# A change to a kernel

A Trainium2 kernel in Tile for eight cores. Each change is traced through the code before it is run; then its result is given, and at the end why.

## The inputs

From the reference program:

~~~python
D_MODEL = 1024
BATCH = 1
SEQ = 512
DEPTH = 2
GRID_W = 64
CTX_LEN = 256
HEAD_DIM = 64
MIX_WIDTH = 1024
N_MOD = 9
FFN_HIDDEN = 2816
NORM_EPS = 1e-6
FOURIER_GROUPS = 4
FOURIER_WIDTH = FOURIER_GROUPS * HEAD_DIM
GLA_HEADS = 6
GLA_DK = 64
GLA_DV = 128
GLA_GATE_RANK = 16
GLA_TAU = 16.0
GLA_CHUNK = 64
CONV_GROUPS = 4
CONV_WIDTH = CONV_GROUPS * HEAD_DIM
CONV_TAPS = 3
DIFF_HEADS = 6
DIFF_DV = 2 * HEAD_DIM
Q_BLOCK = 128
ROPE_THETA = 10000.0
ROPE_AXIS_DIM = HEAD_DIM // 2
N_EVEN = (DEPTH + 1) // 2
N_ODD = DEPTH // 2
EVEN_SPLITS = (FOURIER_WIDTH, GLA_HEADS * GLA_DK, GLA_HEADS * GLA_DK, GLA_HEADS * GLA_DV, GLA_HEADS * GLA_DV, GLA_GATE_RANK, GLA_GATE_RANK)
EVEN_IN = sum(EVEN_SPLITS)
ODD_SPLITS = (CONV_WIDTH, CONV_WIDTH, CONV_WIDTH, DIFF_HEADS * 2 * HEAD_DIM, DIFF_HEADS * 2 * HEAD_DIM, DIFF_HEADS * DIFF_DV)
ODD_IN = sum(ODD_SPLITS)
kernel_name = 'hybrid_fnet_gla_shortconv_diffattn_prefix_dit'
~~~

The reference program's inputs, by name, type and shape, before any split over the cores:

~~~text
x: bfloat16 [1, 512, 1024]
c: bfloat16 [1, 1024]
ctx: bfloat16 [1, 256, 1024]
c_ctx: bfloat16 [1024]
ada_w: bfloat16 [2, 1024, 9216]
ada_b: bfloat16 [2, 9216]
norm_ffn1: bfloat16 [2, 1024]
norm_mix: bfloat16 [2, 1024]
norm_ffn2: bfloat16 [2, 1024]
ffn1_w_in: bfloat16 [2, 1024, 5632]
ffn1_w_out: bfloat16 [2, 2816, 1024]
ffn2_w_in: bfloat16 [2, 1024, 5632]
ffn2_w_out: bfloat16 [2, 2816, 1024]
mix_w_out: bfloat16 [2, 1024, 1024]
even_w_in: bfloat16 [1, 1024, 2592]
gla_gate_w: bfloat16 [1, 2, 16, 384]
gla_gate_b: bfloat16 [1, 2, 384]
gla_norm: bfloat16 [1, 128]
odd_w_in: bfloat16 [1, 1024, 3072]
conv_w: bfloat16 [1, 3, 256]
conv_b: bfloat16 [1, 256]
lambda_q1: bfloat16 [1, 64]
lambda_k1: bfloat16 [1, 64]
lambda_q2: bfloat16 [1, 64]
lambda_k2: bfloat16 [1, 64]
diff_norm: bfloat16 [1, 128]
final_norm: bfloat16 [1024]
~~~

## The kernel

This version passes the check below. Parts that the changes do not touch are left out, as marked.

~~~python
import math
import numpy as np
import ml_dtypes
import concourse.bass as bass
from concourse import mybir
from concourse.kernels.custom_comms import mesh
BF = mybir.dt.bfloat16
F32 = mybir.dt.float32
I32 = mybir.dt.int32
ACT = mybir.ActivationFunctionType
OP = mybir.AluOpType
AX = mybir.AxisListType
D = 1024
KT = 8
# ... lines 15 to 20 stand in the diff
def input_shard_spec():
    r8 = ("core_a", "core_b", "hbm")
    return {
        "ffn1_w_out": (None, r8, None),
        "ffn2_w_out": (None, r8, None),
    }
def _bf(a):
    return np.ascontiguousarray(a).astype(ml_dtypes.bfloat16)
def _tables():
    t = {}
    half = np.zeros((2, 128, 128), np.float64)
    d = np.arange(64)
    for hf in range(2):
        dd = np.arange(32 * hf, 32 * hf + 32)
        ang = 2 * np.pi * np.outer(d, dd) / 64.0
        half[hf, 0:64, 0:32] = np.cos(ang) / 8.0
        half[hf, 0:64, 32:64] = -np.sin(ang) / 8.0
    t["fd"] = _bf(half[:, :, 0:64])
    for n in (256, 512):
        k = np.arange(n)
        ang = 2 * np.pi * (np.outer(k, k) % n) / n
        s = 1.0 / math.sqrt(n)
        cs = np.stack([np.cos(ang) * s, np.sin(ang) * s], axis=1)
# ... lines 44 to 49 left out
    t["ident"] = _bf(np.eye(128))
    perm = np.zeros((128, 128))
    for m in range(128):
        p = m + 16 if (m % 32) < 16 else m - 16
        perm[p, m] = 1.0
    t["perm"] = _bf(perm)
# ... lines 56 to 63 left out
        a = pos * inv[dl % 16]
        cos[p] = np.cos(a)
        sin[p] = np.sin(a) * (-1.0 if (dl % 32) < 16 else 1.0)
    t["rope"] = _bf(np.stack([cos, sin], axis=1))
    sm = np.ones((128, 256), np.float32)
    sm[:, ::64] = 0.0
    t["smask"] = sm
    act = np.zeros((8, 128, 1), np.float32)
    act[0:6] = 1.0
    t["live"] = act
# ... lines 74 to 79 stand in the diff
        if tok == "(":
            cur = []
        elif tok == ")":
            groups.append(cur)
            cur = None
        elif cur is not None:
            cur.append(tok)
        else:
            groups.append([tok])
    return groups
def _rearranged(shape, pattern, sizes):
# ... lines 91 to 100 left out
    for g in _parse(right):
# ... lines 102 to 104 left out
        out.append(prod)
# ... lines 106 to 108 left out
class Lazy:
    def __init__(self, tile, ops, view):
        self.tile, self.ops, self.view = tile, ops, view
# ... lines 112 to 117 left out
    def __getitem__(self, key):
        return Lazy(self.tile, self.ops + [("__getitem__", (key,), {})], self.view[key])
    def rearrange(self, pattern, **sizes):
        shape = _rearranged(self.view.shape, pattern, sizes)
        return Lazy(self.tile, self.ops + [("rearrange", (pattern,), sizes)], _flat(shape))
    def unsqueeze(self, i):
        return Lazy(self.tile, self.ops + [("unsqueeze", (i,), {})], np.expand_dims(self.view, i))
    def to_broadcast(self, shape):
        return Lazy(self.tile, self.ops + [("to_broadcast", (list(shape),), {})], _flat(shape))
    def bitcast(self, dt):
        return Lazy(self.tile, self.ops + [("bitcast", (dt,), {})], self.view)
    def get(self):
        x = self.tile.real
        for name, a, k in self.ops:
            x = getattr(x, name)(*a, **k)
        return x
class Virtual:
    count = 0
    def __init__(self, pool, shape, dt, tag, name, cap, psum, indep):
        self.pool, self.shape, self.dt, self.tag, self.name, self.cap = pool, shape, dt, tag, name, cap
        self.psum, self.indep = psum, indep
        self.real = None
        self.writers, self.readers, self.base = [], [], []
        self.users = 0
        self.slot = None
        Virtual.count += 1
        self.idx = Virtual.count
# ... lines 145 to 161 stand in the diff
        for t in reads:
            deps.update(t.writers)
            deps.update(t.base)
        for t in writes:
            deps.update(t.base)
            if t.indep and not barrier:
                if t.readers:
                    t.base = t.readers + t.writers
                    deps.update(t.base)
                    t.readers, t.writers = [], []
            else:
                deps.update(t.readers)
                deps.update(t.writers)
        for t in writes:
            if t.indep and not barrier:
                t.writers = t.writers + [op]
            elif barrier:
                t.base, t.writers, t.readers = [op], [], []
            else:
                t.base, t.writers, t.readers = [], [op], []
        for t in reads - writes:
            t.readers = t.readers + [op]
        deps.discard(op)
        op.deps = deps
        op.succ = []
        op.tiles = reads | writes
        for t in op.tiles:
            t.users += 1
        self.ops.append(op)
        return op
    def hold(self, tile):
        op = self.ops[-1]
        op.tiles.add(tile)
        tile.users += 1
    def run(self, shared, sems):
        ops = self.ops
        for op in ops:
            for d in op.deps:
                d.succ.append(op)
            op.nd = len(op.deps)
            op.ready = 0.0
        for op in reversed(ops):
            op.prio = -op.idx
            if op.setup and op.succ:
                op.prio = max(x.prio for x in op.succ)
        free = {"PE": 0.0, "DVE": 0.0, "ACT": 0.0, "POOL": 0.0, "SP": 0.0}
        dma_free = 0.0
        ready = {e: [] for e in free}
# ... lines 210 to 212 left out
        for op in ops:
            for t in sorted(op.tiles, key=lambda t: t.idx):
                if t not in left:
                    queue.setdefault(t.tag, []).append(t)
                left[t] = t.users
            if op.nd == 0:
                ready[op.eng].append(op)
        last_end = {}
        table = None
        order = []
        while len(order) < len(ops):
            best = None
            for e, lst in ready.items():
                cand = []
                for op in lst:
                    t0 = max(free[e], op.ready)
                    if e == "SP":
                        t0 = max(t0, dma_free - LOAD_AHEAD)
                    ok = True
                    for t in op.tiles:
                        if t.slot is None:
                            if (t.cap == 1 or t.tag == "ada") and queue[t.tag][0] is not t:
                                ok = False
                                break
                            sl = slots.setdefault(t.tag, {i: 0.0 for i in range(t.cap)})
                            if not sl:
                                ok = False
                                break
                            t0 = max(t0, min(sl.values()))
                    if ok:
                        switch = TABLE_NS if op.table and op.table != table else 0.0
                        cand.append((t0, op, t0 + switch))
# ... lines 245 to 251 stand in the diff
                live = {t.name: (t.tag, left[t]) for t in left if t.slot is not None and left[t]}
                raise RuntimeError("schedule stuck at %d of %d: %s" % (len(order), len(ops), live))
            t0, op, _ = best
            e = op.eng
            if op.table:
                if op.table != table:
                    op.hold += TABLE_NS
                table = op.table
            ready[e].remove(op)
            for t in op.tiles:
                if t.slot is None:
                    sl = slots[t.tag]
                    t.slot = min(sl, key=lambda i: (sl[i], i))
                    del sl[t.slot]
                    queue[t.tag].remove(t)
            op.start = t0
            free[e] = t0 + op.hold
            if op.dma:
                s = max(t0 + op.hold, dma_free)
                dma_free = s + op.dma
                op.end = dma_free + op.lat
            else:
                op.end = t0 + op.hold + op.lat
            for t in op.tiles:
                left[t] -= 1
                last_end[t] = max(last_end.get(t, 0.0), op.end)
                if left[t] == 0:
                    slots[t.tag][t.slot] = last_end[t]
            for x in op.succ:
                x.nd -= 1
                x.ready = max(x.ready, op.end)
                if x.nd == 0:
                    ready[x.eng].append(x)
            order.append(op)
        order.sort(key=lambda o: (o.start, o.idx))
        self.order = order
        self.emit_all(order, shared, sems)
    def place(self, t):
        if t.real is None:
            t.real = t.pool.tile(t.shape, t.dt, name=t.name, tag="%s_%d" % (t.tag, t.slot), bufs=1)
    def emit_all(self, order, shared, sems):
        eng = mybir.EngineType
# ... lines 294 to 297 left out
        with (
            tc.manual_schedule(engines={eng.PE, eng.DVE, eng.Activation, eng.Pool, eng.SP}),
            tc.collective(replica_groups=GROUPS, shared_outs=[t.real[:] for t in shared], sems=sems) as cc,
        ):
            self.cc = cc
            for op in order:
                for t in op.tiles:
                    self.place(t)
                ins = op.emit()
                op.ins = ins
                if op.eng == "SP" and op.start > 4000.0 and ins is not None:
                    prev = [o for o in done if o.end <= op.start + 100.0]
                    if prev:
                        last = max(prev, key=lambda o: o.end)
                        tc.add_manual_dep(
                            ins.ins,
                            last.ins.ins.name,
# ... lines 315 to 317 left out
                if op.eng in ("PE", "DVE", "ACT") and ins is not None:
                    done.append(op)
                    if len(done) > 120:
                        done.pop(0)
class Sym:
    def __init__(self, fn):
        self.fn, self.value = fn, None
    def get(self):
        if self.value is None:
# ... lines 327 to 339 left out
def ds(sym, n):
    return slice(sym, sym + n) if isinstance(sym, int) else Ds(sym, n)
class Dram:
    def __init__(self, ap, ops=()):
        self.ap, self.ops = ap, tuple(ops)
    def __getitem__(self, key):
        return Dram(self.ap, self.ops + (("k", key),))
    def rearrange(self, pattern, **sizes):
        return Dram(self.ap, self.ops + (("r", pattern, sizes),))
    def get(self):
        x = self.ap
        for o in self.ops:
            if o[0] == "k":
                key = o[1] if isinstance(o[1], tuple) else (o[1],)
# ... lines 354 to 361 left out
TABLES = {ACT.Silu: "silu", ACT.Softplus: "softplus", ACT.Exp: "exp"}
TABLE_NS = 1283.0
class Engine:
    def __init__(self, plan, name, obj):
        self.plan, self.name, self.obj = plan, name, obj
    def __getattr__(self, method):
        def call(*a, **k):
# ... lines 369 to 373 left out
            ins = [x for x in list(a) + list(k.values()) if isinstance(x, Lazy) and not any(x is w for w in writes)]
# ... lines 375 to 377 left out
            if self.name == "DVE":
                hold, lat = n * 1.042 + 66 + 15 * scalars, 150
                if method == "tensor_tensor_scan":
                    hold += n * 1.042
                if method == "memset":
                    hold, lat = n * 0.6 + 8, 120
            elif self.name == "ACT":
                hold, lat = n * 0.833 + (51 if psum_in else 93) + 93 * scalars, 190
                if "accum_out" in k:
                    hold += 93
            else:
                rate = {"memset": 0.89, "tensor_scalar": 2.5}.get(method, 1.45)
                hold, lat = n * rate + (10 if method == "memset" else 254), 120
            obj = self.obj
            def emit():
                return getattr(obj, method)(*[_val(x) for x in a], **{q: _val(x) for q, x in k.items()})
            return self.plan.add(
# ... lines 395 to 401 left out
                setup=self.name == "POOL" and method == "tensor_copy",
                table=TABLES.get(a[2]) if method == "activation" else None,
            )
        return call
class Tensor:
    def __init__(self, plan, obj):
        self.plan, self.obj = plan, obj
        self.last, self.calls = None, None
    def _rec(self, out, n, reads, call):
        plan = self.plan
# ... lines 412 to 427 left out
        def emit():
# ... lines 429 to 432 left out
        self.last = plan.add("PE", emit, cost, 200.0, reads, [out.tile])
    def matmul(self, out, lhsT, rhs, start, stop):
        self._rec(
            out,
            rhs.size,
            [lhsT, rhs],
            lambda: self.obj.matmul(out.get(), lhsT=lhsT.get(), rhs=rhs.get(), start=start, stop=stop),
        )
# ... lines 441 to 455 left out
        self.name, self.base, self.ctx = name, base, ctx
        self.cond = 1 if ctx else 0
def kernel(tc, ins, outs):
    plan = Plan(tc)
    nc = Recorder(plan, tc.nc)
    out = outs[0]
    ins = {k: Dram(v) for k, v in ins.items()}
# ... lines 463 to 465 left out
    with tc.sbuf_pool(name="per", bufs=1) as per, tc.psum_pool(name="psp", bufs=1) as psp:
        def P(name, shape, dt=BF, tag=None):
            return Virtual(per, shape, dt, tag or name, name, 1, False, True)
        def W(name, shape, dt=BF, bufs=2):
            return Virtual(per, shape, dt, name, name, bufs, False, True)
        def T1(name, shape, dt=F32):
            return Virtual(per, shape, dt, "t1", name, 6, False, True)
        def G(i, dt=F32):
            return Virtual(per, [128, 256], dt, "g%d" % i, "g%d" % i, 2, False, True)
        def bank(shape=(128, 512), dt=F32, name="ps"):
            return Virtual(psp, list(shape), dt, "ps", name, 5, True, True)
        def small(n=512, dt=F32):
            return bank((128, n), dt)
        def quick(shape, dt=F32, name="pq"):
            return Virtual(psp, list(shape), dt, "pq", name, 3, True, True)
        def ld(out, in_):
# ... lines 482 to 485 left out
            dma = nbytes / 330.0 * (2.0 if shape[-1] * size < 512 else 1.0)
            reads = [in_.tile] if isinstance(in_, Lazy) else []
            writes = [out.tile] if isinstance(out, Lazy) else []
            plan.add(
# ... lines 490 to 495 left out
                dma=max(dma, 60.0),
            )
        def ldk(dst, src, lo, n, parts=2):
# ... lines 499 to 505 left out
        ident = P("ident", [128, 128])
# ... lines 507 to 547 left out
        for i, nm in enumerate(("lambda_q1", "lambda_k1", "lambda_q2", "lambda_k2")):
            ld(out=rows[97 + i : 98 + i, 0:64], in_=ins[nm][:, :])
        ones_bf = P("ones_bf", [128, 128])
        nc.vector.memset(ones_bf[:], 1.0 / D)
        ones_v = P("ones_v", [128, 128])
        nc.vector.memset(ones_v[:], 1.0 / 128)
        ident_f = P("ident_f", [128, 128], F32)
        nc.vector.tensor_copy(ident_f[:], ident[:])
        ones_f = P("ones_f", [128, 128], F32)
        nc.vector.memset(ones_f[:], 1.0)
        ffn_w = {}
        def load_ffn(l, which):
            nm = "ffn%d" % which
# ... lines 561 to 608 left out
        ft256 = P("ft256", [128, 2, 2, 256])
# ... lines 610 to 629 left out
        ow = ins["odd_w_in"]
# ... lines 631 to 635 left out
        perm = P("perm", [128, 128])
        ld(out=perm[:], in_=tabs["perm"][:, :])
        rope = P("rope", [128, 2, 512])
        ld(out=rope[:], in_=tabs["rope"][:, :, :])
        load_mix(1)
        load_ffn(1, 2)
        cols = P("cols", [128, 128], F32)
        csil = P("csil", [128, 2, KT])
        crow = quick([128, 16], BF, "crow")
        nc.tensor.transpose(crow[:], rowc[:], ident[0:16, 0:16])
# ... lines 646 to 649 left out
        nc.tensor.transpose(rowsq[:], rowe[:], ident[0:32, 0:32])
        nc.vector.tensor_copy(colse[:], rowsq[:])
        def exchange(dst, src, **pattern):
            sem = count[0]
            count[0] += 1
            def emit():
                cc = plan.cc
                d = dst.get()
                inc = cc.remote_dma_broadcast_einops(d, src.get(), remote_sem=cc.sems[sem], **pattern)
                cc.wait_inc(cc.sems[sem], inc, acquire=[d])
            plan.add(
                "POOL",
                emit,
# ... lines 663 to 665 left out
                [dst.tile],
                dma=dst.size * (2 if dst.tile.dt == BF else 4) * 128 / 360.0,
            )
        def allgather(dst, src):
            exchange(dst, src, repeat="R p f -> S p R f")
        modt = {}
        def make_mod(key, wt, nblk, src, bcol):
            ps = small()
            for t, b0, n in wt:
                nc.tensor.last = None
                for b in range(n):
                    o = 2 * (b0 + b)
                    for kt in range(KT):
                        nc.tensor.matmul(
                            ps[:, o : o + 2],
                            lhsT=t[:, kt, b * 128 : (b + 1) * 128],
                            rhs=csil[:, :, kt],
                            start=kt == 0,
                            stop=kt == KT - 1,
                        )
            snd = P("ms_" + key, [128, nblk * 2], F32)
            nc.vector.tensor_tensor(
                snd[:].rearrange("p (b c) -> p b c", c=2),
                ps[:, 0 : 2 * nblk].rearrange("p (b c) -> p b c", c=2),
                src[:, bcol : bcol + nblk].unsqueeze(2).to_broadcast([128, nblk, 2]),
                OP.add,
            )
            dst = P("mod_" + key, [128, 8, nblk * 2], F32)
            shared.append(dst)
            allgather(dst[:], snd[:])
            modt[key] = dst
# ... lines 697 to 706 left out
        gain_col = {"1": (colse, 16), "m": (colsm, 16), "2": (cols, 48)}
        amul = {}
        def make_amul(l, w):
            a = P("am%d%s" % (l, w), [128, KT, 2], F32)
            gsrc, g0 = gain_col[w]
            g0 += 8 * l
            nc.vector.scalar_tensor_tensor(
                a[:],
                mod(l, "sc" + w),
                1.0,
                gsrc[:, g0 : g0 + 8].unsqueeze(2).to_broadcast([128, KT, 2]),
                OP.add,
                OP.mult,
            )
# ... lines 721 to 738 stand in the diff
        def row_rstd(c):
# ... lines 740 to 747 stand in the diff
        def norm_gather(c, l, w):
            a = amul[l, w]
            ha = T1("ha" + c.name, [128, KT, 32])
            nc.vector.tensor_tensor(
                ha[:], h[c.name][:], a[:, :, c.cond : c.cond + 1].to_broadcast([128, KT, 32]), OP.mult
            )
            r = row_rstd(c)
            hn = T1("hn" + c.name, [128, KT, 32])
            nc.vector.tensor_tensor(hn[:], ha[:], bc8(r[:]), OP.mult)
            xn = W("xn" + c.name, [128, KT, 32], bufs=1)
            sh = mod(l, "sh" + w)
            nc.vector.tensor_tensor(
                xn[:], hn[:], sh[:, :, c.cond : c.cond + 1].to_broadcast([128, KT, 32]), OP.add
# ... lines 761 to 763 left out
        def reduce_add(c, part, l, gname, scale, dense=False):
            rx = rxs[c.name]
            exchange(
                rx[:], part[:].rearrange("p s k t -> p s (k t)"), rearrange="R p S f -> S p R f"
            )
            if dense:
                ps = T1("dl", [128, 256])
                for q in range(2):
                    hs = slice(128 * q, 128 * q + 128)
                    nc.vector.tensor_reduce(ps[:, hs], rx[:, :, hs].rearrange("p r f -> p f r"), AX.X, OP.add)
            else:
                ps = quick([128, 256])
                for r in range(8):
                    nc.tensor.matmul(ps[:], lhsT=ident[:], rhs=rx[:, r, :], start=r == 0, stop=r == 7)
            g = mod(l, gname)
            dg = T1("dg" + c.name, [128, KT, 32])
            nc.vector.tensor_tensor(
                dg[:],
                ps[:].rearrange("p (k t) -> p k t", k=KT),
                g[:, :, c.cond : c.cond + 1].to_broadcast([128, KT, 32]),
                OP.mult,
            )
            nc.vector.scalar_tensor_tensor(h[c.name][:], dg[:], scale, h[c.name][:], OP.mult, OP.add)
        def evac_part(c, part, ps, i, heavy=False):
            src = ps[:].rearrange("p (f s t) -> p s f t", f=2, s=8)
            dst = part[:, :, 2 * i : 2 * i + 2, :]
            if i % 2 == 0 or heavy:
                nc.scalar.activation(dst, src, ACT.Copy)
            else:
                nc.vector.tensor_copy(dst, src)
        def rhs_of(c, kt):
            return xg[c.name][:, :, kt, :]
        def v3(ap):
            return ap.rearrange("p (r t) -> p r t", t=32)
        def ffn_in(c, l, which):
            wi, wo = ffn_w[l, which]
            acts = []
            for j in range(3):
                m = min(128, FH - 128 * j)
                ps = bank()
                for gu in range(2):
                    nc.tensor.last = None
                    for kt in range(KT):
                        nc.tensor.matmul(
                            v3(ps[0:m, gu * 256 : gu * 256 + 256]),
                            lhsT=wi[:, kt, gu * FH + 128 * j : gu * FH + 128 * j + m],
                            rhs=rhs_of(c, kt),
                            start=kt == 0,
                            stop=kt == KT - 1,
                        )
                th = W("th", [128, 256], F32, bufs=4)
                nc.scalar.activation(th[0:m, :], ps[0:m, 0:256], ACT.Silu)
                act = W("act", [128, 256], bufs=6)
                nc.vector.tensor_tensor(act[0:m, :], th[0:m, :], ps[0:m, 256:512], OP.mult)
                acts.append(act)
# ... lines 819 to 821 left out
        def ffn_out(c, l, which, acts):
            wi, wo = ffn_w[l, which]
            part = W("part" + c.name, [128, 8, KT, 32], bufs=1)
            for i in range(4):
                ps = bank()
# ... lines 827 to 837 left out
                evac_part(c, part, ps, i, heavy=i != 2)
            return part
        def out_proj(c, l, yf, yg):
            wm = mixw[l]
            part = W("part" + c.name, [128, 8, KT, 32], bufs=1)
# ... lines 843 to 860 left out
        for c in order:
# ... lines 862 to 866 left out
                    if op.eng == "SP" and any(t.name in ("wo01", "rowm", "rows", "ada", "live", "we") for t in op.tiles):
# ... lines 868 to 870 left out
            for kt in range(KT):
                part = xg[c.name][:, :, kt, :]
                mul, add = amul[0, "1"][:, kt, c.cond : c.cond + 1], sh[:, kt, c.cond : c.cond + 1]
# ... lines 874 to 877 left out
        for c in order:
# ... lines 879 to 885 left out
            part = ffn_out(c, 0, 1, acts)
# ... lines 887 to 908 left out
        kvL = P("kvL", [128, 8, 128], F32)
# ... lines 910 to 922 left out
        def even_in(c):
# ... lines 924 to 934 left out
            qk = W("qk", [128, 512])
# ... lines 936 to 970 left out
            for dr in range(2):
                sl = slice(64 * dr, 64 * dr + 64)
                (nc.vector if dr else nc.gpsimd).tensor_tensor(
                    qdz[n][sl, :, dr, :],
                    qk[sl, 0:256].rearrange("p (t i) -> p t i", t=2),
                    ep[sl, :].rearrange("p (t i) -> p t i", t=2),
                    OP.mult,
                )
            kd = W("kd", [128, 256])
            nc.vector.tensor_tensor(kd[:], qk[:, 256:512], en[:], OP.mult)
            pk = quick([128, 2, 128], BF, "pk")
            for t in range(2):
                nc.tensor.transpose(pk[:, t, :], kd[:, t * 128 : (t + 1) * 128], ident[:])
            kdt = W("kdt", [128, 2, 128])
            nc.scalar.activation(kdt[:], pk[:], ACT.Copy)
            pa = small()
# ... lines 987 to 995 left out
            nc.vector.tensor_tensor(
                am[:],
                pa[:].rearrange("p (t f) -> p t f", t=2),
                amask[:].rearrange("p d i -> p (d i)").unsqueeze(1).to_broadcast([128, 2, 256]),
                OP.mult,
            )
            attm[n] = am
            pkv = small()
# ... lines 1004 to 1012 left out
            nc.scalar.activation(kvt[0:64, f0 : f0 + 4, :], pv4[0:64, :, :], ACT.Copy)
            nc.scalar.activation(kvt[64:128, b0 : b0 + 4, :], pv4[64:128, ::-1, :], ACT.Copy)
            pu = small(128)
# ... lines 1016 to 1025 left out
        def scan_step(kvt, dect, ssbt, j):
            px, pd = state
            if px is None:
                state[:] = kvt[:, j, :], dect[:, j : j + 1]
                return
            nc.scalar.activation(ssbt[:, j, :], px, ACT.Copy, scale=pd)
            xt = W("xs", [128, 128], F32, bufs=3)
            nc.vector.scalar_tensor_tensor(xt[:], px, pd, kvt[:, j, :], OP.mult, OP.add)
            state[:] = xt[:], dect[:, j : j + 1]
        def gla_out(c):
            n = c.name
            po = small(256)
            f0 = steps[n][2]
            ssbt, last = (ssbC, 3) if c.ctx else (ssbL, 7 - f0)
            for t in range(2):
                base = t * 128
                for dr in range(2):
                    nc.tensor.matmul(
                        po[:, base : base + 128],
# ... lines 1045 to 1049 left out
                for hf in range(2):
                    for dr in range(2):
                        nc.tensor.matmul(
                            po[:, base + 64 * hf : base + 64 * hf + 64],
                            lhsT=ssbt[:, (last - 2 * t - hf) if dr else (2 * t + hf + f0), :],
                            rhs=qdz[n][:, t, dr, 64 * hf : 64 * hf + 64],
                            start=False,
                            stop=hf == 1 and dr == 1,
                        )
            return head_norm(c, po, ggain[:, 0:1], sr[n], "g")
        def head_norm(c, po, gcol, gate, tg):
            n = c.name
# ... lines 1062 to 1070 stand in the diff
            y = W("yg" + n, [128, 256], bufs=1)
            raw = G(0)
            if gate is None:
                nc.vector.tensor_scalar(raw[:], po[:], gcol, None, OP.mult)
            else:
                nc.vector.scalar_tensor_tensor(raw[:], po[:], gcol, gate[:], OP.mult, OP.mult)
            dg = G(1)
            rb = quick([128, 256])
            for t in range(2):
                nc.vector.tensor_scalar(dg[:, 128 * t : 128 * t + 128], ident_f[:], r[:, t : t + 1], None, OP.mult)
            nc.tensor.matmul(rb[:], lhsT=ones_f[:], rhs=dg[:], start=True, stop=True)
            nc.vector.tensor_tensor(y[:], raw[:], rb[:], OP.mult)
            return y
        def fourier(tiles, table, n):
            pf = small()
            T = len(tiles)
            for i, (cn, t) in enumerate(tiles):
                for s in range(2):
                    nc.tensor.matmul(
                        pf[:, 0:n],
                        lhsT=uv[cn][:, t, s, :],
                        rhs=table[:, i, s, :],
# ... lines 1093 to 1096 left out
            nc.scalar.activation(y[:], pf[:, 0:n], ACT.Copy)
            return y
        C, A, B = order
        even_in(C)
        for i in range(4):
            scan_step(kvC, decC, ssbC, i)
        even_in(A)
        even_in(B)
        for i in range(8):
            scan_step(kvL, decL, ssbL, i)
        yf = {}
        for c in (A, C, B):
            yg = gla_out(c)
            if c.ctx:
                yfc = fourier([("C", 0), ("C", 1)], ft256, 256)[:]
            else:
                if not yf:
                    yf["L"] = fourier([("A", 0), ("A", 1), ("B", 0), ("B", 1)], ft512, 512)
                yfc = yf["L"][:, c.base : c.base + 256]
            part = out_proj(c, 0, yfc, yg[:])
            reduce_add(c, part, 0, "gm", 1.0)
            norm_gather(c, 0, "2")
# ... lines 1119 to 1129 stand in the diff
        lam_init = 0.8 - 0.6 * math.exp(-0.3)
        lp = P("lp", [128, 2], F32)
        nc.vector.tensor_tensor(lp[:], cols[:, 97:101:2], cols[:, 98:101:2], OP.mult)
        pl = small(2)
        nc.tensor.matmul(pl[:], lhsT=ones_f[:], rhs=lp[:], start=True, stop=True)
        le = P("le", [128, 2], F32)
        nc.scalar.activation(le[:], pl[:], ACT.Exp)
        nlam = P("nlam", [128, 1], F32)
        nc.vector.tensor_tensor(nlam[:], le[:, 1:2], le[:, 0:1], OP.subtract)
# ... lines 1139 to 1145 stand in the diff
        u = P("convu", [32, 514], F32, tag="ft256")
        nc.gpsimd.memset(u[:], 0.0)
        zb = P("convzb", [32, 512], F32, tag="ft512")
        yconv = P("yconv", [128, 512], tag="vmA")
        nc.gpsimd.memset(yconv[:], 0.0)
        def odd_v(c, kt0):
            pvt = quick([128, 256])
            odd_proj(pvt, 0, c, 2)
            pv = tok_major(c, pvt)
            nc.scalar.activation(
                vall[:, kt0 : kt0 + 2, :], pv[:].rearrange("p (t v) -> p t v", t=2), ACT.Copy
            )
        def odd_proj(ps, off, c, m):
            for kt in range(KT):
                nc.tensor.matmul(
                    v3(ps[:, off : off + 256]),
                    lhsT=wod[:, kt, m * 128 : (m + 1) * 128],
                    rhs=rhs_of(c, kt),
# ... lines 1164 to 1274 stand in the diff
                    nc.scalar.activation(at[:, 3 * kh : 3 * kh + 3, :], pt[:], ACT.Copy)
                for k in range(6):
                    nc.tensor.matmul(
                        po[:, t * 128 : (t + 1) * 128],
                        lhsT=vall[:, k, :],
                        rhs=at[:, k, :],
                        start=k == 0,
# ... lines 1282 to 1299 stand in the diff
            )
            r = row_rstd(c)
            yb = W("xn" + c.name, [128, 2, 4, 32], bufs=1)
            nc.vector.tensor_tensor(
                yb[:].rearrange("p h q t -> p q h t"),
                hg[:].rearrange("p (q h) t -> p q h t", h=2),
                r[:].unsqueeze(1).unsqueeze(1).to_broadcast([128, 4, 2, 32]),
                OP.mult,
            )
            pt = quick([128, 2, 128], BF, "fin")
            for hh in range(2):
                nc.tensor.transpose(pt[:, hh, :], yb[:, hh, :, :].rearrange("p q t -> p (q t)"), ident[:])
            yr = W("yr", [128, 2, 128])
            nc.scalar.activation(yr[:], pt[:], ACT.Copy)
            yg = xg[c.name][:].rearrange("p r k t -> p r (k t)")
            allgather(yg, yr[:].rearrange("p h f -> p (h f)"))
            ov = out[0, c.base : c.base + 256, :].rearrange("(r t) (q f) -> q t r f", t=32, q=4)
            for q in range(4):
                ld(out=ov[q], in_=yg[32 * q : 32 * q + 32, :, :])
        plan.run(shared, count[0])
~~~

## The check

Each version is built for the chip and then run in the instruction-level simulator with its race detector on. The run must end, and the outputs must be finite and agree with the reference within bounds. A version can fail by a data race, a semaphore race, a deadlock, NaN or inf, wrong values, a read of memory that it has not written, or a refusal by the build. The simulator fills memory that was never written with NaN and refuses most reads of bytes that still belong to an earlier tile. Tile gives a tile its slot at its first write; tiles of one tag take their slots in the order in which the code first writes them, while other ready work may be reordered; a deadlock over slots is found when the kernel is built.

## Change 1, to the kernel above

~~~diff
--- before.py
+++ after.py
@@ -15,6 +15,9 @@
 FFN = 2816
 FH = FFN // 8
 EPS = 1e-6
+RS_LEAD = math.sqrt(0.375518181)
+RS_MID = -1.25213251 / RS_LEAD
+RS_END = 1.87661453
 GROUPS = [list(range(8))]
 ROPE_THETA = 10000.0
 M9 = ("sh1", "sc1", "g1", "shm", "scm", "gm", "sh2", "sc2", "g2")
@@ -74,6 +77,8 @@
     return t
 PE_NS = 1.0 / 1.95
 LOAD_AHEAD = 700.0
+PATIENCE = {"PE": 0, "DVE": 0, "ACT": 0, "POOL": 0.0, "SP": 0.0}
+PATIENCE_NS = 400
 def _parse(side):
     groups, cur, depth = [], None, 0
     for tok in side.replace("(", " ( ").replace(")", " ) ").split():
@@ -145,17 +150,19 @@
     def __getitem__(self, key):
         return Lazy(self, [("__getitem__", (key,), {})], _flat(self.shape)[key])
 class Op:
-    __slots__ = ("eng", "emit", "hold", "lat", "deps", "succ", "tiles", "prio", "start", "end", "dma", "ins", "idx", "nd", "ready", "setup", "table")
+    __slots__ = ("eng", "emit", "hold", "lat", "deps", "succ", "tiles", "prio", "start", "end", "dma", "ins", "idx", "nd", "ready", "setup", "table", "crit")
 class Plan:
     def __init__(self, tc):
         self.tc, self.nc = tc, tc.nc
         self.ops = []
+        self.crit = False
     def add(self, eng, emit, hold, lat, reads, writes, dma=0.0, barrier=False, setup=False, table=None):
         op = Op()
         op.eng, op.emit, op.hold, op.lat, op.dma = eng, emit, hold, lat, dma
         op.idx = len(self.ops)
         op.ins = None
         op.table = table
+        op.crit = self.crit
         op.setup = eng == "SP" or barrier or setup
         deps = set()
         reads, writes = set(reads), set(writes)
@@ -245,7 +252,9 @@
                 if not cand:
                     continue
                 tmin = min(x[2] for x in cand)
-                pick = min((x for x in cand if x[2] <= tmin + 1.0), key=lambda x: (-x[1].prio, x[1].idx))
+                first = min((x for x in cand if x[2] <= tmin + 1.0), key=lambda x: (-x[1].prio, x[1].idx))
+                slack = max(1.0, min(PATIENCE[e] * first[1].hold, PATIENCE_NS))
+                pick = min((x for x in cand if x[2] <= tmin + 1.0 or (x[1].crit and x[2] <= tmin + slack)), key=lambda x: (-x[1].prio, x[1].idx))
                 if best is None or pick[0] < best[0]:
                     best = pick
             if best is None:
@@ -721,18 +730,19 @@
             amul[l, w] = a
         def RT(i, n, dt):
             return Virtual(per, [128, n], dt, "rt%d" % i, "rt", 3, False, True)
+        eps_t = P("eps_t", [1, 32], F32)
+        nc.vector.memset(eps_t[:], EPS)
+        def add_eps(ps, n):
+            nc.tensor.matmul(ps, lhsT=ones_f[0:1, :], rhs=eps_t[0:1, 0:n], start=True, stop=False)
         def rsqrt(dst, ps, n):
-            v = RT(0, n, F32)
-            nc.vector.tensor_scalar(v[:], ps, EPS, None, OP.add)
             z = RT(1, n, I32)
-            nc.vector.tensor_scalar(z[:], v[:].bitcast(I32), 1, None, OP.logical_shift_right)
-            nc.vector.tensor_scalar(z[:], z[:], -1.0, 1597463007.0, OP.mult, OP.add)
+            nc.vector.tensor_scalar(z[:], ps.bitcast(I32), -0.5, 1597463007.0, OP.mult, OP.add)
             y = z[:].bitcast(F32)
             a = RT(2, n, F32)
-            for i in range(2):
-                nc.vector.scalar_tensor_tensor(a[:], y, -0.5, y, OP.mult, OP.mult)
-                nc.vector.tensor_tensor(a[:], a[:], v[:], OP.mult)
-                nc.vector.scalar_tensor_tensor(dst if i else y, a[:], 1.5, y, OP.add, OP.mult)
+            nc.vector.scalar_tensor_tensor(a[:], y, RS_LEAD, y, OP.mult, OP.mult)
+            nc.vector.tensor_tensor(a[:], a[:], ps, OP.mult)
+            nc.vector.scalar_tensor_tensor(a[:], a[:], RS_MID, a[:], OP.add, OP.mult)
+            nc.vector.scalar_tensor_tensor(dst, a[:], RS_END, y, OP.add, OP.mult)
         h = {}
         def bc8(ap):
             return ap.unsqueeze(1).to_broadcast([128, KT, 32])
@@ -740,8 +750,9 @@
             sq = W("sq" + c.name, [128, KT, 32], bufs=1)
             nc.scalar.activation(sq[:], h[c.name][:], ACT.Square)
             ps = quick([128, 32])
+            add_eps(ps[:, 0:32], 32)
             for kt in range(KT):
-                nc.tensor.matmul(ps[:, 0:32], lhsT=ones_bf[:], rhs=sq[:, kt, :], start=kt == 0, stop=kt == KT - 1)
+                nc.tensor.matmul(ps[:, 0:32], lhsT=ones_bf[:], rhs=sq[:, kt, :], start=False, stop=kt == KT - 1)
             r = W("rstd" + c.name, [128, 32], F32)
             rsqrt(r[:], ps[:, 0:32], 32)
             return r
@@ -1062,9 +1073,10 @@
             sq = W("hsq", [128, 256])
             nc.scalar.activation(sq[:], po[:], ACT.Square)
             pm = quick([128, 2])
+            add_eps(pm[:], 2)
             for t in range(2):
                 nc.tensor.matmul(
-                    pm[:, t : t + 1], lhsT=sq[:, 128 * t : 128 * t + 128], rhs=ones_v[:, 0:1], start=True, stop=True
+                    pm[:, t : t + 1], lhsT=sq[:, 128 * t : 128 * t + 128], rhs=ones_v[:, 0:1], start=False, stop=t == 1
                 )
             r = W("hr", [128, 2], F32)
             rsqrt(r[:], pm[:], 2)
@@ -1119,11 +1131,11 @@
         make_mod("1", ada1, 9, cols, 81)
         for w in ("1", "m", "2"):
             make_amul(1, w)
-        for c in (A, C, B):
+        for c in (C, A, B):
             part = ffn(c, 0, 2)
             reduce_add(c, part, 0, "g2", 0.5, c.name in "A")
             norm_gather(c, 1, "1")
-        for c in (B, A, C):
+        for c in (A, C, B):
             part = ffn(c, 1, 1)
             reduce_add(c, part, 1, "g1", 0.5, c.name in "B")
             norm_gather(c, 1, "m")
@@ -1139,7 +1151,9 @@
         nc.vector.tensor_scalar(nlam[:], nlam[:], -lam_init, None, OP.add)
         dgain = P("dgain", [128, 1], F32)
         nc.vector.tensor_scalar(dgain[:], cols[:, 91:92], live[:, 0:1], 1.0 - lam_init, OP.mult, OP.mult)
-        kall = P("kall", [128, 768], tag="kvL")
+        early, late = A, B
+        kall = P("kall", [128, 512], tag="kvL")
+        klate = P("klate", [128, 256], tag="kvC2")
         vall = P("vall", [128, 6, 128], tag="ssbL")
         qz = P("qz", [128, 2, 512], tag="kvC")
         nc.gpsimd.memset(qz[:], 0.0)
@@ -1164,111 +1178,142 @@
                     start=kt == 0,
                     stop=kt == KT - 1,
                 )
-        def odd_lat(c):
-            n = c.name
+        koff = {early.name: 0, "C": 256, late.name: 512}
+        def odd_rot(c, m, scale):
             o = c.base
-            ps = bank()
-            odd_proj(ps, 0, c, 0)
-            odd_proj(ps, 256, c, 1)
-            qk = W("qk", [128, 512])
-            nc.scalar.activation(qk[:, 0:256], ps[:, 0:256], ACT.Copy, scale=0.125)
-            nc.scalar.activation(qk[:, 256:512], ps[:, 256:512], ACT.Copy)
+            ps = small(256)
+            odd_proj(ps, 0, c, m)
+            qk = W("qk", [128, 256], bufs=4)
+            nc.scalar.activation(qk[:], ps[:], ACT.Copy, scale=scale)
+            pp = small(256)
+            nc.tensor.matmul(pp[:], lhsT=perm[:], rhs=qk[:], start=True, stop=True)
+            t1 = G(2 * m)
+            nc.gpsimd.tensor_tensor(t1[:], qk[:], rope[:, 0, o : o + 256], OP.mult)
+            t2 = G(2 * m + 1)
+            nc.vector.tensor_tensor(t2[:], pp[:], rope[:, 1, o : o + 256], OP.mult)
+            return t1, t2
+        def odd_q(c):
+            t1, t2 = odd_rot(c, 0, 0.125)
+            for s in range(2):
+                sl = slice(64 * s, 64 * s + 64)
+                nc.vector.tensor_tensor(qz[sl, s, c.base : c.base + 256], t1[sl, :], t2[sl, :], OP.add)
+        def odd_k(c):
+            k0 = koff[c.name]
+            if c.ctx:
+                ps = small(256)
+                odd_proj(ps, 0, c, 1)
+                nc.vector.tensor_copy(kall[:, k0 : k0 + 256], ps[:])
+            else:
+                t1, t2 = odd_rot(c, 1, 1.0)
+                dst = klate[:] if c is late else kall[:, k0 : k0 + 256]
+                nc.vector.tensor_tensor(dst, t1[:], t2[:], OP.add)
+            odd_v(c, k0 // 128)
+        def odd_z(c):
+            o = c.base
             pz = small(256)
             odd_proj(pz, 0, c, 3)
-            pp = small()
-            nc.tensor.matmul(pp[:], lhsT=perm[:], rhs=qk[:], start=True, stop=True)
-            rot = []
-            for a in range(2):
-                t1 = G(2 * a)
-                nc.vector.tensor_tensor(t1[:], qk[:, 256 * a : 256 * a + 256], rope[:, 0, o : o + 256], OP.mult)
-                t2 = G(2 * a + 1)
-                nc.vector.tensor_tensor(t2[:], pp[:, 256 * a : 256 * a + 256], rope[:, 1, o : o + 256], OP.mult)
-                rot.append((t1, t2))
-            (q1, q2), (k1, k2) = rot
-            for s in range(2):
-                sl = slice(64 * s, 64 * s + 64)
-                nc.vector.tensor_tensor(qz[sl, s, o : o + 256], q1[sl, :], q2[sl, :], OP.add)
-            nc.vector.tensor_tensor(kall[:, o : o + 256], k1[:], k2[:], OP.add)
             nc.scalar.activation(zb[:, o : o + 256], pz[0:32, :], ACT.Copy)
-            zx = P("zx" + n, [32, 256], F32, tag="uvA")
+            zx = P("zx" + c.name, [32, 256], F32, tag="uvA")
             nc.scalar.activation(zx[:], pz[64:96, :], ACT.Copy)
             nc.vector.tensor_tensor(u[:, 1 + o : 257 + o], zx[:], pz[32:64, :], OP.mult)
-            odd_v(c, o // 128)
-        def odd_ctx(c):
-            ps = small(256)
-            odd_proj(ps, 0, c, 1)
-            nc.vector.tensor_copy(kall[:, 512:768], ps[:])
-            odd_v(c, 4)
         def conv():
             cw = lambda i: cols[0:32, 93 + i : 94 + i]
             y1 = P("cy1", [32, 512], F32, tag="cyC")
-            nc.vector.tensor_scalar(y1[:], u[:, 0:512], cw(0), cols[0:32, 96:97], OP.mult, OP.add)
+            nc.gpsimd.tensor_scalar(y1[:], u[:, 0:512], cw(0), cols[0:32, 96:97], OP.mult, OP.add)
             y2 = P("cy2", [32, 512], F32, tag="cyA")
-            nc.vector.scalar_tensor_tensor(y2[:], u[:, 1:513], cw(1), y1[:], OP.mult, OP.add)
+            nc.gpsimd.scalar_tensor_tensor(y2[:], u[:, 1:513], cw(1), y1[:], OP.mult, OP.add)
             y3 = P("cy3", [32, 512], F32, tag="cyB")
-            nc.vector.scalar_tensor_tensor(y3[:], u[:, 2:514], cw(2), y2[:], OP.mult, OP.add)
-            nc.vector.tensor_tensor(yconv[0:32, :], y3[:], zb[:], OP.mult)
-        def attn(c):
+            nc.gpsimd.scalar_tensor_tensor(y3[:], u[:, 2:514], cw(2), y2[:], OP.mult, OP.add)
+            nc.gpsimd.tensor_tensor(yconv[0:32, :], y3[:], zb[:], OP.mult)
+        def attn_early(c):
+            res = []
+            for t in range(2):
+                q0 = c.base + 128 * t
+                sm = W("asum", [128, 4], F32)
+                nm = W("anm", [128, 4], F32)
+                pr = []
+                for s in range(2):
+                    ps = bank()
+                    nc.tensor.matmul(
+                        ps[:], lhsT=qz[:, s, q0 : q0 + 128], rhs=kall[:], start=True, stop=True
+                    )
+                    p = W("ap%d" % s, [128, 512])
+                    plan.hold(p)
+                    plan.hold(sm)
+                    nc.vector.tensor_reduce(nm[:, s : s + 1], ps[:], AX.X, OP.max, negate=True)
+                    nc.scalar.activation(
+                        p[:], ps[:], ACT.Exp, bias=nm[:, s : s + 1], accum_out=sm[:, s : s + 1]
+                    )
+                    pr.append(p)
+                res.append((sm, nm, pr))
+            return res
+        def attn_late(c, res):
             po = quick([128, 256])
             for t in range(2):
                 q0 = c.base + 128 * t
-                pr, sm = [], W("asum", [128, 4], F32)
+                sm, nm, pr = res[t]
                 pc = bank()
                 for s in range(2):
                     nc.tensor.matmul(
                         pc[:, 256 * s : 256 * s + 256],
                         lhsT=qz[:, s, q0 : q0 + 128],
-                        rhs=kall[:, 512:768],
+                        rhs=klate[:],
                         start=True,
                         stop=True,
                     )
-                plan.hold(sm)
-                first = plan.ops[-1]
-                cm = W("acm", [128, 2], F32)
-                nc.vector.tensor_reduce(cm[:], pc[:].rearrange("p (s k) -> p s k", s=2), AX.X, OP.max)
+                nc.vector.tensor_reduce(
+                    nm[:, 2:4], pc[:].rearrange("p (s k) -> p s k", s=2), AX.X, OP.max, negate=True
+                )
+                lp2 = W("alp", [128, 2, 256])
                 for s in range(2):
-                    ps = bank()
-                    nc.tensor.matmul(
-                        ps[:], lhsT=qz[:, s, q0 : q0 + 128], rhs=kall[:, 0:512], start=True, stop=True
-                    )
-                    plan.ops[-1].deps.add(first)
-                    nm2 = W("anm2", [128, 1], F32, bufs=4)
-                    nc.vector.tensor_reduce(nm2[:], ps[:], AX.X, OP.max)
-                    nm = W("anm", [128, 1], F32, bufs=4)
-                    nc.vector.tensor_scalar(nm[:], nm2[:], cm[:, s : s + 1], -1.0, OP.max, OP.mult)
-                    p = W("ap%d" % s, [128, 768])
                     nc.scalar.activation(
-                        p[:, 0:512], ps[:], ACT.Exp, bias=nm[:, 0:1], accum_out=sm[:, 2 * s : 2 * s + 1]
-                    )
-                    nc.scalar.activation(
-                        p[:, 512:768],
+                        lp2[:, s, :],
                         pc[:, 256 * s : 256 * s + 256],
                         ACT.Exp,
-                        bias=nm[:, 0:1],
-                        accum_out=sm[:, 2 * s + 1 : 2 * s + 2],
+                        bias=nm[:, 2 + s : 3 + s],
+                        accum_out=sm[:, 2 + s : 3 + s],
                     )
-                    pr.append(p)
+                ng = W("ang", [128, 2], F32)
+                nc.vector.tensor_tensor(ng[:], nm[:, 0:2], nm[:, 2:4], OP.min)
+                fd4 = W("afd", [128, 2, 2], F32)
+                nc.vector.tensor_tensor(
+                    fd4[:], ng[:].unsqueeze(1).to_broadcast([128, 2, 2]), nm[:].rearrange("p (g s) -> p g s", g=2), OP.subtract
+                )
+                f4 = W("af4", [128, 4], F32)
+                nc.scalar.activation(f4[:], fd4[:].rearrange("p g s -> p (g s)"), ACT.Exp)
+                w4 = W("aw4", [128, 4], F32)
+                nc.vector.tensor_tensor(w4[:], f4[:], sm[:], OP.mult)
                 st2 = W("ast", [128, 2], F32)
-                nc.vector.tensor_tensor(st2[:], sm[:, 0:4:2], sm[:, 1:4:2], OP.add)
+                nc.vector.tensor_tensor(st2[:], w4[:, 0:2], w4[:, 2:4], OP.add)
                 rc = W("arc", [128, 2], F32)
                 nc.vector.reciprocal(rc[:], st2[:])
+                q4 = W("aq4", [128, 2, 2], F32)
+                nc.vector.tensor_tensor(
+                    q4[:], f4[:].rearrange("p (g s) -> p g s", g=2), rc[:].unsqueeze(1).to_broadcast([128, 2, 2]), OP.mult
+                )
                 dgs = []
-                for s in range(2):
-                    dg = W("adg%d" % s, [128, 128])
-                    if s == 0:
-                        nc.vector.tensor_scalar(dg[:], ident[:], rc[:, 0:1], None, OP.mult)
-                    else:
-                        nc.vector.tensor_scalar(dg[:], ident[:], rc[:, 1:2], nlam[:, 0:1], OP.mult, OP.mult)
-                    dgs.append(dg)
+                for g in range(2):
+                    for s in range(2):
+                        dg = W("adg%d%d" % (g, s), [128, 128])
+                        if s == 0:
+                            nc.vector.tensor_scalar(dg[:], ident[:], q4[:, g, 0:1], None, OP.mult)
+                        else:
+                            nc.vector.tensor_scalar(
+                                dg[:], ident[:], q4[:, g, 1:2], nlam[:, 0:1], OP.mult, OP.mult
+                            )
+                        dgs.append(dg)
                 at = W("aat", [128, 6, 128])
                 for kh in range(2):
                     pt = quick([128, 3, 128], F32, "pt")
                     for k in range(3):
+                        kt = 3 * kh + k
                         for s in range(2):
                             nc.tensor.matmul(
                                 pt[:, k, :],
-                                lhsT=pr[s][:, (3 * kh + k) * 128 : (3 * kh + k + 1) * 128],
-                                rhs=dgs[s][:],
+                                lhsT=pr[s][:, kt * 128 : (kt + 1) * 128]
+                                if kt < 4
+                                else lp2[:, s, (kt - 4) * 128 : (kt - 3) * 128],
+                                rhs=dgs[2 * (kt // 4) + s][:],
                                 start=s == 0,
                                 stop=s == 1,
                             )
@@ -1282,18 +1327,26 @@
                         stop=k == 5,
                     )
             return head_norm(c, po, dgain[:, 0:1], None, "a")
-        odd_lat(A)
-        odd_lat(B)
-        odd_ctx(C)
-        conv()
-        for c in (A, B):
-            y = attn(c)
+        def mix_tail(c, y):
             part = out_proj(c, 1, yconv[:, c.base : c.base + 256], y[:])
             reduce_add(c, part, 1, "gm", 1.0)
             norm_gather(c, 1, "2")
-        for c in (A, B):
+        odd_k(C)
+        odd_k(early)
+        odd_q(early)
+        odd_z(early)
+        pe = attn_early(early)
+        odd_k(late)
+        y = attn_late(early, pe)
+        odd_z(late)
+        conv()
+        mix_tail(early, y)
+        odd_q(late)
+        pl = attn_early(late)
+        mix_tail(late, attn_late(late, pl))
+        for c in (early, late):
             part = ffn(c, 1, 2)
-            reduce_add(c, part, 1, "g2", 0.5, c.name == "A")
+            reduce_add(c, part, 1, "g2", 0.5, c is early)
             hg = T1("ha" + c.name, [128, KT, 32])
             nc.vector.tensor_tensor(
                 hg[:], h[c.name][:], cols[:, 64:72].unsqueeze(2).to_broadcast([128, KT, 32]), OP.mult
~~~

### Trace

1. The diff, in order.
   - Constants `RS_LEAD`, `RS_MID` and `RS_END` are added.
   - `PATIENCE`/`PATIENCE_NS`, slot `crit` and `Plan.crit` are added, and the pick rule gains a slack term.
   - `eps_t` [1,32] F32 and `add_eps` are added. `rsqrt` now reads PSUM directly and drops tag `rt0`.
   - `row_rstd` and `head_norm` open their `pq` groups with `add_eps`.
   - Two FFN loops change chunk order.
   - `kall` shrinks to [128,512], and `klate` appears under tag `kvC2`.
   - `odd_lat`/`odd_ctx` become `odd_rot`, `odd_q`, `odd_k` and `odd_z`.
   - `conv` moves to GpSimd.
   - `attn` splits into `attn_early`/`attn_late` with tags `alp`, `ang`, `afd`, `af4`, `aw4`, `aq4` and `adg00`..`adg11`.
   - The tail of the program is reordered.

2. Scheduler: can patience alter the order? Every `PATIENCE` value is 0, so `slack = max(1.0, min(0, 400))` is 1.0. The `crit` branch then admits only what `tmin + 1.0` already admits. All five engine keys exist, and `crit` is in `__slots__`. The old rule stands.

3. `rsqrt` arithmetic. With w = v·y², the first two steps give a = 0.6128·w. `(a + RS_MID) * a` is 0.3755w² − 1.2521w, and adding `RS_END` at w = 1 gives 0.37552 − 1.25213 + 1.87661 = 1.0000. The seed `bits * -0.5 + 1597463007` is the usual magic guess, computed in fp32. Rounding near 2^30 costs at most some tens of units of the last place of the int, which is negligible. A seed error near 3.4% shrinks roughly cubically to about 1e-4. That is below bf16 rounding, so the values hold.

4. `rsqrt` operands. `ps.bitcast(I32)` is a 4-byte PSUM read. `tensor_tensor(a[:], a[:], ps, OP.mult)` has one PSUM tensor input, which the Trainium skill's PSUM page allows (one, not two). The callers pass `ps[:, 0:32]` and `pm[:]`, both `Lazy`, which has `bitcast`. All are legal.

5. `add_eps`: `ones_f[0:1, :]` is [1,128] and `eps_t[0:1, 0:n]` is [1,n], so the product is EPS on 128 partitions × n columns. `ones_f` is memset to 1.0 and `eps_t` to EPS before any call. In `head_norm`, `start=True` covers both columns; then t=0 and t=1 add with `start=False`. Does column 0 suffer without a stop? The PSUM page says `last_mm` has no observable effect, and `gla_out` already leaves its hf=0 columns without one. Both groups are recorded after `sq`, with no other engine's operation between their matmuls. How `_rec` folds them is among lines left out; the kt loops already depend on it.

6. FFN order: C, A, B and then A, C, B. `part`, `rx`, `xn` and `h` are per chunk, and dependencies follow the recording order. `norm_gather(c, 1, "1")` for each chunk still precedes its `ffn(c, 1, 1)`. The exchange count is unchanged.

7. Key layout. `koff` is A 0, C 256, B 512. `odd_k(C)` writes `kall[:, 256:512]`, `odd_k(A)` writes `kall[:, 0:256]`, and B goes to `klate[:]`. `odd_v(c, k0 // 128)` fills `vall` slots 2-3 for C, 0-1 for A and 4-5 for B. In `attn_late`, kt 0..3 read `pr[s]` (A,A,C,C) and kt 4,5 read `lp2` columns 0:128 and 128:256 (B,B). Then `vall[:, k, :]` matches. All six slots are recorded before the late reads, since `odd_k(late)` precedes `attn_late(early, pe)`.

8. Softmax merge. `nm` holds −max in columns (g,s) = 0..3. `ng = min` is −M. `fd4 = ng - nm` is m_g − M, at most 0, so Exp cannot overflow. `w4[:, 0:2] + w4[:, 2:4]` is the denominator per s. `q4 = f4 * rc`, and `dgs[2 * (kt // 4) + s]` picks g=0 for kt 0..3 and g=1 for 4,5. `nlam` multiplies s=1 only. The result equals the former weighting.

9. `qz` hazard: `odd_q(late)` is recorded after A's score matmuls. `qz` then has readers, so `t.base = t.readers + t.writers` makes B's writes wait. A's reads depend on the memset and on A's writes. Could the memset land later than `odd_q(early)`? It needs only the `kvC` slot, freed after the layer-0 scan, and an idle GpSimd turn. `odd_q` waits for two further FFN rounds. The memset takes the earlier start.

10. Slots during attention. A's t=0,1 fill both slots of `ap0`, `ap1`, `asum` and `anm`. Can B take one that A still needs? B's early matmuls read `qz` written after A's late score matmuls, so A already owns all its pairs. `hold` ties `ap` and `sm` to the matmul that takes the bank, so no bank waits on an `ap` slot. A's slots free through `pt`, whose `pq` need is one of three while `po` holds one. `nm` frees ahead of `sm`, which frees at `w4`.

11. `nm` ordering: exp s=0 reads `nm`, so the s=1 reduce waits for it through `base`. This is a serialization only; the s=0 exp needs nothing from s=1.

12. `odd_q(late)` holds one `g0` and one `g1` slot until A's score matmuls end. `head_norm` for A needs one of each; there are two of each, and A's own `odd_q` has finished. No circle forms.

13. Tag `qk`: the new tiles say `bufs=4`, but `slots.setdefault` keeps the first cap of 2. Slot tiles `qk_0` and `qk_1` serve both shapes, the smaller [128,256] included. Two slots suffice since `t1` and `pp` release them.

14. GpSimd work: `t1` reads `qk` and `rope`, and `conv` reads `u`, `cols`, `y1`, `y2`, `y3` and `zb`. All are SBUF; `t2`, which reads PSUM, stays on VectorE. Is `scalar_tensor_tensor` accepted on GpSimd? The Trainium skill does not say, so this stays a residual risk. `odd_z` of both chunks precedes `conv`, so `u` and `zb` are written; `u`'s edge columns come from the memset.

15. Space: `ap` shrinks by 2 KiB, `alp` adds 2 KiB, `adg` about 1 KiB and `klate` 0.5 KiB. The total cannot be formed.

16. Weighing: no step ends in a fault. B's writes of `qz` wait for A's late reads through `t.base = t.readers + t.writers`. What remains is the builder's acceptance of `nc.gpsimd.scalar_tensor_tensor` and `negate=True`. A pass is expected.

Verdict before the run: it passes the check (chance of passing: 75 in 100).

### Result

The version was refused by the build.

~~~text
ValueError: I-2737: Engine Pool is invalid for TensorScalarPtr instruction. Must be DVE. A scalar_tensor_tensor runs only on the Vector engine (DVE), and the compiler refuses the program. Use nc.vector.scalar_tensor_tensor
~~~

## Trying a fix

The message refuses engine Pool for a `TensorScalarPtr` instruction and names its source, a `scalar_tensor_tensor`, which must run on DVE. Steps 14 and 16 left that acceptance open. The change moved the four operations of `conv` from `nc.vector` to `nc.gpsimd`; those that write `y2` and `y3` are `scalar_tensor_tensor` calls, with `cw(1)` and `cw(2)` as scalars. Every other printed `scalar_tensor_tensor` is on `nc.vector`. A repair can give exactly these two to the Vector engine. Splitting each into a Pool multiply and a Pool add would keep them on Pool, but would need further tiles. The message's own remedy needs none. The `tensor_scalar` into `y1` and the `tensor_tensor` into `yconv` are other calls and keep the move to GpSimd.

~~~diff
--- before.py
+++ after.py
@@ -1222,7 +1222,7 @@
             nc.gpsimd.tensor_scalar(y1[:], u[:, 0:512], cw(0), cols[0:32, 96:97], OP.mult, OP.add)
             y2 = P("cy2", [32, 512], F32, tag="cyA")
-            nc.gpsimd.scalar_tensor_tensor(y2[:], u[:, 1:513], cw(1), y1[:], OP.mult, OP.add)
+            nc.vector.scalar_tensor_tensor(y2[:], u[:, 1:513], cw(1), y1[:], OP.mult, OP.add)
             y3 = P("cy3", [32, 512], F32, tag="cyB")
-            nc.gpsimd.scalar_tensor_tensor(y3[:], u[:, 2:514], cw(2), y2[:], OP.mult, OP.add)
+            nc.vector.scalar_tensor_tensor(y3[:], u[:, 2:514], cw(2), y2[:], OP.mult, OP.add)
             nc.gpsimd.tensor_tensor(yconv[0:32, :], y3[:], zb[:], OP.mult)
         def attn_early(c):
~~~

Both refused calls now run on DVE, and no `scalar_tensor_tensor` on Pool remains in print. The plan still records `y1`, `y2`, `y3` and `yconv` in that order with their reads and writes, so the two engine crossings are ordered, and no tile or byte is added. The risk is that Pool also refuses the `tensor_scalar` with its two pointer scalars, or that the early refusal hid a fault in space, slots or the new attention. Chance of passing: 73 in 100.

The patched version passed the check.

The patched version passed the check, but was not run on a chip. The patch cures the fault for the check: `y2` and `y3` go to DVE. It gives up that part of the move to GpSimd. The passing build also accepted `nc.gpsimd.tensor_scalar` with two pointer scalars, which the forecast held open, and `negate=True`. No other printed place needs the mend. The forecast was wrong that a split into a Pool multiply and a Pool add would need further tiles: the product can be written into `y2` and `y1` added to it in place, as `rsqrt` multiplies `a[:]` in place, and likewise for `y3`.

## Why change 1 failed

The deciding rule comes from the build's message: a `scalar_tensor_tensor` belongs to the Vector engine, wherever its operands lie. The printed lines of `Engine.__getattr__` apply no such rule; they record the call under either engine, and `getattr(obj, method)` issues it later from `emit_all`. Before the change, `conv` made all its calls through `nc.vector`, which kept these two lines legal.

On a chip. The build refuses this version, so no program exists and nothing reaches a chip.

The trace in hindsight. Step 14 reached the exact place. It asked "Is `scalar_tensor_tensor` accepted on GpSimd?" and let it stand as "a residual risk"; step 16 repeated it and forecast a pass. What it did check is that all operands are in SBUF, which settles memory access and not whether the engine has the instruction. The printed code gave a hint: in the kernel before the change every printed `scalar_tensor_tensor` is on `nc.vector`, while the printed GpSimd calls are `memset` and `tensor_tensor`, and `Engine` names besides them only `tensor_scalar` in the cost rates and `tensor_copy` in the `setup` test. That is a hint, not the rule.

Step 9 argues that the `qz` memset lands first by its earlier start. But the plan does give an edge: a memset is recorded with `barrier`, which sets `t.base = [op]`, and a later write to an `indep` tile takes `t.base` into its dependencies. The order in which the two are emitted thus does not rest on the plan's modelled times alone. The refused version never tested that; the patched version keeps the same lines and passed.

To carry over. When a change moves a call from `nc.vector` to `nc.gpsimd`, check each method separately for being an instruction that Pool accepts; SBUF operands do not settle it, and `scalar_tensor_tensor` is Vector only by the build's message.
